# A change to a kernel

A Trainium2 kernel in raw Bass. Each change is traced through the code before it is run; then its result is given, and at the end why.

## The inputs

From the reference program:

~~~python
D_MODEL = 1024
BATCH = 1
SEQ = 256
DEPTH = 2
HEAD_DIM = 64
N_HEADS = D_MODEL // HEAD_DIM
D_FF = 4 * D_MODEL
DECAY_LORA = 64
AAA_LORA = 64
GATE_LORA = 160
N_SHIFT_MIX = 6
BLOCK_Q = 128
N_A_LAYERS = DEPTH // 2
N_B_LAYERS = DEPTH - N_A_LAYERS
NORM_EPS = 1e-6
GN_EPS = 64e-5
N_MIXERS = 2
NEG = -1e30
D_FF_2 = 4 * D_MODEL
RET_HEADS = 4
RET_DK = D_MODEL // RET_HEADS
RET_DV = 2 * RET_DK
RET_CHUNK = 128
RET_THETA = 10000.0
RET_IN = 2 * RET_HEADS * RET_DK + 2 * RET_HEADS * RET_DV
MOBA_HEADS = 8
MOBA_DH = D_MODEL // MOBA_HEADS
MOBA_BLOCK = 256
MOBA_TOPK = 3
MOBA_QCHUNK = 8
ROPE_THETA = 500000.0
ROPE_DIM = MOBA_DH // 4
MOBA_IN = 3 * MOBA_HEADS * MOBA_DH
_drawn_inputs = setup_inputs
def setup_inputs(seed=0):
    out = dict(first_inputs(seed))
    for name, value in second_inputs(seed + 1).items():
        if name != "x":
            out[name + "_2"] = value
    return out
def setup_inputs(seed=0):
    import zlib
    import numpy as np
    out = dict(_drawn_inputs(seed))
    spreads = {}
    factors = {'rwkv_w1': 8.0,
     'rwkv_w2': 8.0,
     'rwkv_a0': 2.977,
     'rwkv_a1': 3.052,
     'rwkv_a2': 3.171,
     'rwkv_k_k': 4.025,
     'rwkv_lnx_w': 2.787,
     'rwkv_lnx_b': 5.155,
     'kv_norm_g': 2.99,
     'k_norm_g': 5.84,
     'attn_norm_g': 5.918,
     'q_norm_g': 6.089,
     'ln_mlp_post_1_2': 2.787,
     'ln_mix_post_1_2': 2.904}
    for name, (base, spread) in spreads.items():
        noise = np.random.default_rng([zlib.crc32(name.encode()), seed]).standard_normal(out[name].shape)
        drawn = base * np.exp(spread * noise) if base else spread * noise
        out[name] = __import__('jax').numpy.asarray(drawn.astype(out[name].dtype))
    for name, factor in factors.items():
        out[name] = (out[name] * factor).astype(out[name].dtype)
    return out
~~~

## The kernel

This version passes the check below. Parts that the changes do not touch are left out, as marked.

~~~python
from contextlib import ExitStack
import numpy as np
import concourse.bass as bass
from concourse import mybir
F32 = mybir.dt.float32
F32R = mybir.dt.float32r
ACT = mybir.ActivationFunctionType
ALU = mybir.AluOpType
AXX = mybir.AxisListType.X
P = 128
D = 1024
T = 256
FF = 4096
MT = T // P
KT = D // P
RAW_RING, SPLIT_RING = 4, 2
UK, UN = 4, 512
# ... lines 18 to 83 left out
def constants():
# ... lines 85 to 99 left out
    h = np.arange(D) // HD
# ... lines 101 to 121 left out
def build(nc, a, out):
    with ExitStack() as ctx:
# ... lines 124 to 127 left out
        X = sb("X", [P, MT, D])
# ... lines 129 to 152 left out
        def gain(name, k):
            i = VECS.index(name)
# ... lines 155 to 160 left out
        post_ss = small[:, 8:12].rearrange("p (m n) -> p m n", m=2)
        post_ms, post_sd, post_rstd = small[:, 12:14], small[:, 14:16], small[:, 16:18]
        eps_col = small[:, 22:23]
        norm_v, norm_w = small[:, 24:26], small[:, 26:28]
# ... lines 165 to 168 left out
        XN, JUNK = at(4096, MT, D), at(6144, 2, UN)
# ... lines 170 to 178 left out
        w2s, a2s, g2a, g2b = at(10496, D), at(11520, D), at(12544, D), at(13568, D)
        QUARTER = GATE - P
        rT, kT, V, G = at(14592, KT, T), at(16640, KT, T), at(18688, MT, D), at(20736, MT, D)
# ... lines 182 to 190 left out
        Y = at(0, MT, D)
# ... lines 192 to 197 left out
        W = at(9264, D)
# ... lines 199 to 208 left out
        fK, fKP, fV, fQ = at(0, KT, T), at(8240, NH, T), at(12336, MT, D), at(14384, KT, T)
# ... lines 210 to 214 left out
        fO, fCAUSAL = at(22192, MT, D), at(7200, 384)
        rDEC, rCOS, rSIN = at(0, RET_H, T), at(1024, T), at(1280, T)
        rQ, rK = at(1536, RET_H, 2, T), at(7168, RET_H, 2, T)
        rV, rG = at(9216, MT, 2 * D), at(13312, MT, 2 * D)
# ... lines 219 to 221 left out
        POST = at(20224, 2, D)
# ... lines 223 to 225 left out
        mK, mV = at(7168, KT, T), at(9216, MT, D)
        mL, mE, mPT = at(11264, 2, 384), at(12032, 2, 384), at(12800, 2, 384)
        mO = at(13568, MT, D)
        raw_landed = [sem(f"raw_landed{i}") for i in range(RAW_RING)]
        hi_done, lo_done, unit_used = sem("hi_done"), sem("lo_done"), sem("unit_used")
# ... lines 231 to 241 left out
        row_ready, half_done = sem("row_ready"), sem("half_done")
        first_columns = sem("first_columns")
        differences, rate_weighted = sem("differences"), sem("rate_weighted")
        pss_done, pms_done, psd_done, ptmp_done = (sem(n) for n in (
            "pss_done", "pms_done", "psd_done", "ptmp_done"))
# ... lines 247 to 337 left out
        def _(act):
            done = [0]
            def hi_unit(u):
                act.wait_ge(raw_landed[u % RAW_RING], raw_full(u))
                for e in range(2):
                    ks = slice(e * UK // 2, (e + 1) * UK // 2)
                    if u >= SPLIT_RING:
                        act.wait_ge(unit_used, 2 * (u - SPLIT_RING) + e + 1)
# ... lines 346 to 364 left out
            def root(name):
                act.wait_ge(ms_done, ROOTS[name] + 1)
                act.activation(norm_sd, norm_v, ACT.Sqrt).then_inc(sd_done, 1)
            def norm_first():
# ... lines 369 to 371 left out
                act.activation(XM[0][:, 4:6].rearrange("p k t -> p (k t)"), X[:, 1, UN:D], ACT.Square,
# ... lines 373 to 375 left out
                for f in range(2):
                    s = slice(f * UN, (f + 1) * UN)
                    act.activation(XN[:, 1, s], X[:, 1, s], ACT.Copy, scale=norm_rstd[:, 1:2]).then_inc(xn_act, 1)
            def fetch(func, i=0):
                act.activation(small[:, i:i + 1], eps_col, func)
            def turn_hi(name, banks=None):
                i = TI[name]
                _, g, kt, _, half = TURNS[i]
                for b in banks or range(kt // 2):
                    act.wait_ge(turned, TURNED0[i] + b + 1)
                    if name == "attn":
                        act.wait_ge(turned_lo, SPLIT0[TI["kv"]] + b + 1)
                    src = bank_kt(turn_bank(name, b))
                    if g is None:
                        x = turn_slot(name, b)
                        act.activation(XH[:, x:x + 2], src, ACT.Copy).then_inc(turned_hi, 1)
                        continue
                    for j in range(2):
                        k = 2 * b + j
                        ins = act.activation(XH[:, half * KT + k], src[:, j], ACT.Copy, scale=gain(g, k))
                    ins.then_inc(turned_hi, 1)
            def read_chunk(name, n, put, ahead=False):
                g, kt = CHUNK0[name] + n, dict((q[0], q[1]) for q in GEMMS)[name]
                ue = U0[name] + (n + 1) * kt // UK
                hi_upto(ue + 1)
                act.wait_ge(unit_used, 2 * (ue))
                if ahead:
                    hi_upto(ue + 2)
                for j in range(2):
                    put(n, j, psum[(g % 2) * 2 + j]).then_inc(acc_read["act"], 1)
            def by_feature(dst):
                return lambda n, j, b: act.activation(
                    dst[:, 4 * n + 2 * j:4 * n + 2 * j + 2], b[:, :].rearrange("p (a t) -> p a t", a=2), ACT.Copy)
            def squared_and_scaled(dst, g):
                def put(n, j, b):
                    k = 4 * n + 2 * j
                    ins = act.activation(fSQ[:, k:k + 2], b[:, :].rearrange("p (a t) -> p a t", a=2), ACT.Square)
                    if n == 1 and j == 1:
                        ins.then_inc(sq_ready, 1)
                    for e in range(2):
                        ins = act.activation(dst[:, k + e], b[:, e * T:(e + 1) * T], ACT.Copy, scale=gain(g, k + e))
                    return ins
                return put
            def by_token_plain(dst):
                return lambda n, j, b: act.activation(dst[:, j, n * UN:(n + 1) * UN], b[:, :], ACT.Copy)
            def by_token(dst, func=ACT.Copy):
                return lambda n, j, b: act.activation(dst[:, j, n * UN:(n + 1) * UN], b[:, :], func,
                                                      scale=norm_rstd[:, j:j + 1])
            def mlp(i, after):
                b, name, t0 = U0[f"mlp{i}"], f"mlp{i}", 4 * MLP_STEPS * i
                def low_half(t):
                    if t % 4 < 3:
                        act.wait_ge(up_done, (t0 + t) // 4 * 3 + t % 4 + 1)
                    else:
                        act.wait_ge(unit_used, 2 * (b + (t - 3 if t > 3 else 2)))
                    if t0 + t >= 4:
                        act.wait_ge(up_sum, t0 + t - 3)
                    act.activation(UPL[:, t % 4], psum[up_bank(t)][:, T:2 * T], ACT.Copy).then_inc(up_low, 1)
                def hidden_hi(t):
                    act.wait_ge(square_done, t0 + t + 1)
                    act.activation(XH[:, KT + t % 8], HID[:, t % 4], ACT.Copy).then_inc(h_hi, 1)
                hi_upto(b + 2)
                for j in range(MLP_STEPS):
                    ua = b + (4 * j - 2 if j else 0)
                    hi_upto(ua + 3)
                    low_half(4 * j)
                    low_half(4 * j + 1)
                    low_half(4 * j + 2)
                    hi_upto(ua + 4)
                    low_half(4 * j + 3)
                    if 1 <= j <= 4:
                        square(name, j - 1)
                    hidden_hi(4 * j)
                    hidden_hi(4 * j + 1)
                    hidden_hi(4 * j + 2)
                    hidden_hi(4 * j + 3)
                    if j:
                        hi_upto(ua + 6)
                hi_upto(b + MLP_UNITS)
                if after:
                    hi_upto(b + MLP_UNITS + 1)
                    turn_hi(after, (0, 1))
                    hi_upto(b + MLP_UNITS + 2)
            def post_norm(i, u_of, bank0):
                order = squares_order(i)
                hi_upto(u_of(0) + 1)
                for q, (n, m) in enumerate(order):
                    if (q == 2 if i == 0 else q == 0) and i < 3:
                        hi_upto(u_of(1))
                        hi_upto(u_of(1) + 1)
                    if m == 0 and n:
                        act.wait_ge(half_done, i + 1)
                    else:
                        act.wait_ge(unit_used, 2 * (u_of(n)))
                    if i in (1, 2) and (n, m) == (0, 0):
                        act.wait_ge(ptmp_done, 4 * i + 1)
                    if n:
                        act.wait_ge(pss_done, 4 * i + order.index((0, m)) + 1)
                    act.activation(JUNK[:, m], psum[bank0 + 2 * n + m][:, :], ACT.Square,
# ... lines 475 to 482 stand in the diff
                act.wait_ge(sums_ms, i + 1)
                r = rn if i == 0 else frn
                act.activation(r, r, ACT.Sqrt).then_inc(sums_sd, 1)
            def head_exp(a0, h, L, E):
                act.wait_ge(maxed, a0 + h + 1)
                if h >= 2:
                    act.wait_ge(e_turned, a0 + h - 1)
                for m in range(MT):
                    c0, c1 = (0, P) if m == 0 else (P, 3 * P)
                    ins = act.activation(E[:, h % 2, c0:c1], L[:, h % 2, c0:c1], ACT.Exp,
                                         bias=att_nmax[:, h % 4, m:m + 1],
                                         accum_out=att_sum[:, h % 16, m:m + 1])
                ins.then_inc(expd, 1)
            def attention(a0, heads, L, E, PT, ring, name):
                for h in range(1, heads + 1):
                    if h < heads:
                        head_exp(a0, h, L, E)
                    if h >= 1:
                        g = h - 1
                        act.wait_ge(e_turned, a0 + g + 1)
                        if g >= ring:
                            act.wait_ge(av_prod, a0 + g - ring + 1)
                        act.activation(PT[:, g % ring], psum[2 + g % 2][:, 0:384], ACT.Copy).then_inc(pt_ready, 1)
            act.wait_ge(eps_ready, 1)
            fetch(ACT.Sqrt)
            norm_first()
            act.wait_ge(vecs_in, 16)
            def first_turned(b):
                act.wait_ge(turned, b + 1)
                for j in range(2):
                    k = 2 * b + j
                    ins = act.activation(hT[:, k], bank_kt(4 + b)[:, j], ACT.Copy, scale=gain("rwkv_norm_g", k))
                ins.then_inc(hT_ready, 1)
            def first_to_hi(b):
                act.wait_ge(first_mixed, b + 1)
                act.activation(XH[:, 2 * b:2 * b + 2], XM[0][:, 2 * b:2 * b + 2], ACT.Copy).then_inc(first_hi, 1)
            first_turned(0)
            hi_upto(1)
            first_to_hi(0)
            for b in range(1, 4):
                first_turned(b)
            hi_upto(2)
            for b in range(1, 4):
                first_to_hi(b)
            def mix_to_hi(order, half):
                act.wait_ge(mixed, order)
                act.activation(XH[:, half * KT:(half + 1) * KT], XM[order % 2], ACT.Copy).then_inc(mix_hi, 1)
            hi_upto(3)
            act.wait_ge(differences, 4)
            for k in range(KT):
                ins = act.activation(XA[:, k], xxT[:, k], ACT.Copy, scale=gain("mu4", k))
            ins.then_inc(rate_weighted, 1)
            read_chunk("k", 0, by_feature(kT))
            hi_upto(4)
            mix_to_hi(2, 1)
            read_chunk("k", 1, by_feature(kT))
            hi_upto(6)
            act.wait_ge(lora1, 2)
            for q, (dst, func) in enumerate(((tw, ACT.Tanh), (ta, ACT.Copy))):
                for e in range(2):
                    ins = act.activation(dst[e * LORA:(e + 1) * LORA, :], psum[4][q * LORA:(q + 1) * LORA, 0:T], func)
                ins.then_inc(lora1_act, 1)
            mix_to_hi(4, 0)
            read_chunk("v", 0, by_token_plain(V))
            def low_rank_out(q, dst, bias):
                for b in range(4):
                    act.wait_ge(lora2, 4 * q + b + 1)
                    for j in range(2):
                        ins = act.activation(dst[:, 2 * b + j], bank_kt(4 + b)[:, j], ACT.Sigmoid,
                                             bias=gain(bias, 2 * b + j))
                    ins.then_inc(lora2_read, 1)
            act.wait_ge(mixed, 5)
            low_rank_out(0, sT, "w0")
            act.wait_ge(prepared, 1)
            head_squares(0, KKR)
            hi_upto(U0["v"] + 4)
            act.wait_ge(lora1, 3)
            act.wait_ge(lora2_read, 4)
            act.wait_ge(mix_lo, 2)
            act.activation(lwT, sT, ACT.Copy, scale=-float(np.exp(-0.5))).then_inc(lw_ready, 1)
# ... lines 563 to 573 left out
            act.activation(E2, Lx, ACT.Exp, scale=-1.0).then_inc(exps_ready, 1)
# ... lines 575 to 579 left out
            for p in range(KT):
                ins = act.activation(sqT[:, p], aT[:, p], ACT.Identity, scale=gain("k_a", p), bias=key_rest[:, p:p + 1])
# ... lines 582 to 604 left out
            def norm_root(r):
                act.wait_ge(gn_ms, r + 1)
                act.activation(gn_var, gn_var, ACT.Sqrt).then_inc(gn_sd, 1)
# ... lines 608 to 610 left out
            for c in range(2):
# ... lines 612 to 635 left out
                for f in range(2):
                    act.wait_ge(t12_prod, 2 * c + f + 1)
                    act.activation(PM[c][0:HD, f], psum[6 + f][0:HD, :].rearrange("p (h s) -> p h s", h=KT),
                                   ACT.Copy, scale=-1.0).then_inc(t12_ready, 1)
# ... lines 640 to 644 left out
                for g in range(4):
# ... lines 646 to 649 left out
                    act.activation(SR[g % 2], psum[4][:, 0:256], ACT.Copy, scale=-1.0).then_inc(rhs_ready, 1)
# ... lines 651 to 685 left out
            fetch(ACT.Sqrt)
# ... lines 687 to 698 left out
            act.activation(fl[0:NH, :], fl[0:NH, :], ACT.Exp, scale=-1.0).then_inc(f_abs, 1)
            act.wait_ge(f_abs, 2)
            act.activation(fl[0:NH, :], fl[0:NH, :], ACT.Ln, bias=1.0).then_inc(f_ln, 1)
# ... lines 702 to 715 left out
            fetch(ACT.Sqrt)
# ... lines 717 to 734 left out
            def head_root(h):
                act.wait_ge(ret_ms, h + 1)
                act.activation(ret_sums[:, 2 * h:2 * h + 2], ret_sums[:, 2 * h:2 * h + 2], ACT.Sqrt).then_inc(ret_sd, 1)
# ... lines 738 to 743 left out
            fetch(ACT.Sqrt)
# ... lines 745 to 748 left out
            fetch(ACT.Sqrt, 28)
# ... lines 750 to 759 left out
            fetch(ACT.Sqrt, 30)
# ... lines 761 to 789 left out
            fetch(ACT.Sqrt)
# ... lines 791 to 798 left out
        def _(dve):
            done = [0]
            steps = [0]
            def step(ins):
                steps[0] += 1
                ins.then_inc(dve_step, 1)
                dve.wait_ge(dve_step, steps[0])
# ... lines 806 to 819 left out
            def stats(name):
                n = NORM0[TI[name]]
                dve.wait_ge(ss_done, 4 * (n + 1))
                step(dve.tensor_tensor(norm_ms, norm_ss[:, :, 0], norm_ss[:, :, 1], ALU.add))
                last = dve.tensor_scalar(norm_v, norm_ms, 1.0 / D, NORM_EPS, ALU.mult, ALU.add)
# ... lines 825 to 827 left out
                else:
                    step(last)
                if name in ("mlp0", "mlp1"):
                    last = dve.reciprocal(norm_w, norm_v)
                elif name in ("mlp2", "mlp3"):
                    last = dve.scalar_tensor_tensor(norm_w, norm_v, NORM_EPS, norm_v, ALU.mult, ALU.mult)
                else:
                    if name == "kv":
                        dve.tensor_scalar(norm_w, norm_v, HD * NORM_EPS, None, ALU.mult)
                    dve.wait_ge(sd_done, ROOTS[name] + 1)
                    last = dve.reciprocal(norm_rstd, norm_sd)
                last.then_inc(rstd_done, 1)
                dve.wait_ge(rstd_done, n + 1)
            def norm_first():
                dve.wait_ge(x_in[2], 16)
                step(dve.tensor_tensor(XN[:, 0, UN:D], X[:, 0, UN:D], X[:, 0, UN:D], ALU.mult))
                dve.tensor_reduce(norm_ss[:, 0, 1:2], XN[:, 0, UN:D], AXX, ALU.add).then_inc(ss_done, 1)
                stats("rwkv")
                for f in range(2):
                    s = slice(f * UN, (f + 1) * UN)
                    dve.tensor_scalar(XN[:, 0, s], X[:, 0, s], norm_rstd[:, 0:1], None, ALU.mult).then_inc(xn_ready, 1)
            def turn_lo(name, banks=None):
                i = TI[name]
                _, g, kt, _, half = TURNS[i]
                for b in banks or range(kt // 2):
                    dve.wait_ge(turned_hi, SPLIT0[i] + b + 1)
                    src = bank_kt(turn_bank(name, b))
                    k = turn_slot(name, b)
                    if g is None:
                        dve.tensor_tensor(XL[:, k:k + 2], src, XH[:, k:k + 2].bitcast(F32), ALU.subtract)\
                            .then_inc(turned_lo, 1)
                        continue
                    for j in range(2):
                        ins = dve.scalar_tensor_tensor(XL[:, k + j], src[:, j], gain(g, 2 * b + j),
                                                       XH[:, k + j].bitcast(F32), ALU.mult, ALU.subtract)
                    ins.then_inc(turned_lo, 1)
            def residual_chunks(name, after):
                for n in range(2):
                    g = CHUNK0[name] + n
                    ue = U0[name] + 3 + n
                    lo_upto(ue + 1)
                    if n:
                        turn_lo(after, (0, 1))
                    dve.wait_ge(unit_used, 2 * (ue))
                    for m in range(MT):
                        x = X[:, m, n * UN:(n + 1) * UN]
                        dve.tensor_tensor(x, x, psum[(g % 2) * 2 + m][:, :], ALU.add).then_inc(residual, 1)
            def mlp(i, after):
                b, name, t0 = U0[f"mlp{i}"], f"mlp{i}", 4 * MLP_STEPS * i
                def hidden(t):
                    dve.wait_ge(up_low, t0 + t + 1)
                    dve.tensor_tensor(UPZ[:, t % 2], psum[up_bank(t)][:, 0:T], UPL[:, t % 4], ALU.add)\
                        .then_inc(up_sum, 1)
                    dve.wait_ge(up_sum, t0 + t + 1)
                    dve.scalar_tensor_tensor(HID[:, t % 4], UPZ[:, t % 2], 0.0, UPZ[:, t % 2], ALU.max, ALU.mult)\
                        .then_inc(square_done, 1)
                def hidden_lo(t):
                    dve.wait_ge(h_hi, t0 + t + 1)
                    dve.tensor_tensor(XL[:, KT + t % 8], HID[:, t % 4], XH[:, KT + t % 8].bitcast(F32), ALU.subtract)\
                        .then_inc(h_lo, 1)
                lo_upto(b + 2)
                for j in range(MLP_STEPS):
                    ua = b + (4 * j - 2 if j else 0)
                    lo_upto(ua + 3)
                    hidden(4 * j)
                    hidden(4 * j + 1)
                    hidden(4 * j + 2)
                    lo_upto(ua + 4)
                    hidden(4 * j + 3)
                    for f in range(UK):
                        hidden_lo(4 * j + f)
                    if j:
                        lo_upto(ua + 6)
                    if j == 5:
                        stats(name)
                lo_upto(b + MLP_UNITS)
                if after:
                    for n in range(2):
                        if n:
                            lo_upto(b + MLP_UNITS + 1)
                            turn_lo(after, (0, 1))
                        dve.wait_ge(unit_used, 2 * (b + MLP_UNITS - 1 + n))
                        for m in range(MT):
                            x = X[:, m, n * UN:(n + 1) * UN]
                            dve.scalar_tensor_tensor(x, psum[2 + 2 * n + m][:, :], norm_w[:, m:m + 1], x,
                                                     ALU.mult, ALU.add).then_inc(residual, 1)
                    lo_upto(b + MLP_UNITS + 2)
                    turn_lo(after, (2, 3))
            def post_norm(i, ue, bank0, row):
                if i % 2 == 0:
# ... lines 918 to 963 stand in the diff
                dve.tensor_scalar(r, psum[bank][:, 0:T], scale, eps, ALU.mult, ALU.add).then_inc(sums_ms, 1)
            def head_inverses(i):
                r = rn if i == 0 else frn
                dve.wait_ge(sums_sd, i + 1)
                if i == 0:
                    step(dve.tensor_scalar(r, r, 1e-12, None, ALU.max))
                dve.reciprocal(r, r).then_inc(rn_ready, 1)
            def head_sums(i, scale, eps):
                head_means(i, scale, eps)
                head_inverses(i)
            def att_norm(a0, g, dh, O):
                per = 512 // (MT * dh)
                h0, h1 = g * per, (g + 1) * per
                dve.wait_ge(expd, a0 + h1)
                s = att_sum[:, h0:h1]
                step(dve.reciprocal(s, s))
                dve.wait_ge(av_prod, a0 + h1)
                src = psum[6 + g % 2][:, :].rearrange("p (h m d) -> p m h d", h=per, m=MT)
                for m in range(MT):
                    ins = dve.tensor_tensor(
                        O[:, m, h0 * dh:h1 * dh].rearrange("p (h d) -> p h d", h=per), src[:, m],
                        s[:, :, m:m + 1].broadcast_to((P, per, dh)), ALU.mult)
                ins.then_inc(att_out, 1)
            def attention(a0, heads, scale, L, CAUSAL, dh, O, name):
                per = 512 // (MT * dh)
                for h in range(heads + 4):
                    if h < heads:
                        dve.wait_ge(logits, a0 + h + 1)
                        if h >= 2:
                            dve.wait_ge(expd, a0 + h - 1)
                        dve.scalar_tensor_tensor(L[:, h % 2], psum[h % 2][:, 0:384], scale, CAUSAL,
                                                 ALU.mult, ALU.add).then_inc(masked, 1)
                        dve.wait_ge(masked, a0 + h + 1)
                        for m in range(MT):
                            c0, c1 = (0, P) if m == 0 else (P, 3 * P)
                            ins = dve.tensor_reduce(att_nmax[:, h % 4, m:m + 1], L[:, h % 2, c0:c1], AXX, ALU.max,
                                                    negate=True)
                        ins.then_inc(maxed, 1)
                    g = h - 4
                    if 0 <= g < heads - 1 and g % per == per - 1:
                        att_norm(a0, g // per, dh, O)
                turn_lo(name, (0, 1))
                att_norm(a0, 3, dh, O)
                lo_upto(U0[name] + 3)
                turn_lo(name, (2, 3))
            dve.memset(eps_col, NORM_EPS).then_inc(eps_ready, 1)
            norm_first()
            def mix_tiles(order, mu, ks):
                for k in ks:
                    ins = dve.scalar_tensor_tensor(XM[order % 2][:, k], xxT[:, k], gain(f"mu{mu}", k), hT[:, k],
                                                   ALU.mult, ALU.add)
                return ins
            def mix(order, mu):
                mix_tiles(order, mu, range(KT)).then_inc(mixed, 1)
            def mix_to_lo(j, order, half):
                dve.wait_ge(mix_hi, j)
                s = slice(half * KT, (half + 1) * KT)
                dve.tensor_tensor(XL[:, s], XM[order % 2], XH[:, s].bitcast(F32), ALU.subtract).then_inc(mix_lo, 1)
            def first_to_lo(b):
                dve.wait_ge(first_hi, b + 1)
                s = slice(2 * b, 2 * b + 2)
                dve.tensor_tensor(XL[:, s], XM[0][:, s], XH[:, s].bitcast(F32), ALU.subtract).then_inc(first_lo, 1)
            for b in range(4):
                s = slice(2 * b, 2 * b + 2)
                dve.wait_ge(hT_ready, b + 1)
                dve.tensor_tensor(xxT[:, s, 1:T], hT[:, s, 0:T - 1], hT[:, s, 1:T], ALU.subtract)
                dve.tensor_scalar(xxT[:, s, 0:1], hT[:, s, 0:1], -1.0, None, ALU.mult).then_inc(differences, 1)
                dve.wait_ge(differences, b + 1)
                mix_tiles(0, 2, range(2 * b, 2 * b + 2)).then_inc(first_mixed, 1)
                if b == 0:
                    lo_upto(1)
                    first_to_lo(0)
                if b == 2:
                    first_to_lo(1)
                    lo_upto(2)
                    first_to_lo(2)
            first_to_lo(3)
            mix_tiles(1, 1, range(2))
            lo_upto(3)
            mix_tiles(1, 1, range(2, KT)).then_inc(mixed, 1)
# ... lines 1044 to 1047 left out
            dve.tensor_tensor(XA, XA, hT, ALU.add).then_inc(mixed, 1)
# ... lines 1049 to 1058 left out
            dve.tensor_scalar(key_rest, vecs[:, VECS.index("k_a"), :], -1.0, 1.0, ALU.mult, ALU.add).then_inc(rest_ready, 1)
# ... lines 1060 to 1068 left out
            step(dve.memset(ones, 1.0))
            lw16 = lwT.rearrange("p k (c t) -> p (k c) t", c=2)
            for q in range(2 * KT):
                ins = dve.tensor_tensor_scan(Lx[:, q, 1:LW], ones, lw16[:, q], 0.0, ALU.mult, ALU.add)
            step(ins)
            Lc = Lx.rearrange("p (k c) t -> p k c t", c=2)
            step(dve.tensor_copy(mids, Lx[:, :, HD:HD + 1]))
            mid2 = mids.rearrange("p (k c) o -> p k (c o)", c=2)
            step(dve.tensor_tensor(state_scale, Lc[:, :, 0, P], mid2[:, :, 0], ALU.subtract))
            step(dve.tensor_tensor(state_scale, state_scale, mid2[:, :, 1], ALU.add))
# ... lines 1079 to 1094 left out
            step(dve.tensor_tensor(aT, kkT, aT, ALU.mult))
# ... lines 1096 to 1106 left out
            def prepare(c):
# ... lines 1108 to 1110 left out
                for f in range(2):
                    dve.wait_ge(turn_prod, 2 * c + f + 1)
                    step(dve.tensor_tensor(TI_[:, f], bank8(6 + f), eight(0), ALU.mult))
                    dve.tensor_tensor(TI_[:, f], TI_[:, f], eight(1), ALU.add).then_inc(ti_ready, 1)
# ... lines 1115 to 1151 left out
            def group_norm(r, part):
                y2 = Y[:, r // 2, (r % 2) * UN:(r % 2 + 1) * UN]
                y = y2.rearrange("p (h d) -> p h d", h=8)
                if part == 0:
                    dve.wait_ge(y_ready, 2 * r + 2)
                    step(dve.tensor_reduce(gn_mean, y, AXX, ALU.add))
                    step(dve.tensor_scalar(gn_mean, gn_mean, 1.0 / HD, None, ALU.mult))
                elif part == 1:
                    dve.tensor_tensor(y, y, gn_mean.unsqueeze(2).broadcast_to((P, 8, HD)), ALU.subtract)\
                        .then_inc(y_centred, 1)
                elif part == 2:
                    dve.wait_ge(y_squared, r + 1)
                    step(dve.tensor_reduce(gn_var, YQS[r].rearrange("p (h d) -> p h d", h=8), AXX, ALU.add))
                    dve.tensor_scalar(gn_var, gn_var, 1.0 / HD, GN_EPS, ALU.mult, ALU.add).then_inc(gn_ms, 1)
                elif part == 3:
                    dve.wait_ge(gn_sd, r + 1)
                    step(dve.reciprocal(gn_var, gn_var))
                    step(dve.tensor_tensor(y, y, gn_var.unsqueeze(2).broadcast_to((P, 8, HD)), ALU.mult))
                elif part == 4:
                    dve.wait_ge(gate_ready, r + 1)
                    step(dve.tensor_tensor(y2, y2, G[:, r // 2, (r % 2) * UN:(r % 2 + 1) * UN], ALU.mult))
                else:
                    v = W[:, (r % 2) * UN:(r % 2 + 1) * UN] if r >= 2 else V[:, 0, r * UN:(r + 1) * UN]
                    dve.tensor_tensor(y2, y2, v, ALU.add)\
# ... lines 1176 to 1259 left out
            step(dve.tensor_copy(fc[0:NH, :], psum[5][0:NH, T:2 * T]))
            step(dve.tensor_tensor(fz[0:NH, :], psum[5][0:NH, 0:T], fc[0:NH, :], ALU.add))
            step(dve.tensor_tensor(fz[0:NH, :], psum[6][0:NH, 0:T], fz[0:NH, :], ALU.mult))
            dve.tensor_scalar(fz[0:NH, :], fz[0:NH, :], fbias[0:NH, :], None, ALU.add).then_inc(f_z, 1)
# ... lines 1264 to 1269 left out
            step(dve.scalar_tensor_tensor(fz[0:NH, :], fz[0:NH, :], 0.0, fl[0:NH, :], ALU.min, ALU.subtract))
            step(dve.memset(fl, 1.0))
            step(dve.tensor_tensor_scan(fc[0:NH, :], fl[0:NH, :], fz[0:NH, :], 0.0, ALU.mult, ALU.add))
# ... lines 1273 to 1289 left out
            step(dve.tensor_tensor(rSIN, psum[6][:, 0:T], rSIN, ALU.mult))
            cos2 = rCOS.unsqueeze(1).broadcast_to((P, 2, T))
            sin2 = rSIN.unsqueeze(1).broadcast_to((P, 2, T))
            for i, (name, dst) in enumerate((("rq", rQ), ("rk", rK))):
                for n in range(2):
                    g = CHUNK0[name] + n
                    ue = U0[name] + 2 * (n + 1)
                    lo_upto(ue + 1)
                    dve.wait_ge(unit_used, 2 * (ue))
                    for j in range(2):
# ... lines 1300 to 1306 left out
                        dve.tensor_tensor(dst[:, h, 1], rB[s][:, 0], rA[s][:, 1], ALU.add).then_inc(rotated, 1)
                        if j == 0:
                            lo_upto(ue + 2)
# ... lines 1310 to 1317 left out
            def head_mean(h):
                dve.wait_ge(ret_ss, 2 * h + 2)
                q = ret_sums[:, 2 * h:2 * h + 2]
                dve.tensor_scalar(q, q, 1.0 / RET_DV, NORM_EPS, ALU.mult, ALU.add).then_inc(ret_ms, 1)
            def head_norm(h):
                q = ret_sums[:, 2 * h:2 * h + 2]
                dve.wait_ge(ret_sd, h + 1)
                step(dve.reciprocal(q, q))
# ... lines 1326 to 1368 left out
            step(dve.tensor_tensor(mSIN, psum[6][:, 0:T], mSIN, ALU.mult))
            dve.wait_ge(rope_zeroed, 1)
            cos2, sin2 = (v.unsqueeze(1).broadcast_to((P, 2, T)) for v in (mCOS, mSIN))
            def read_turned(name, dst, n):
                g, ue = CHUNK0[name] + n, U0[name] + 2 * (n + 1)
                lo_upto(ue + 1)
                dve.wait_ge(unit_used, 2 * (ue))
                for j in range(2):
# ... lines 1377 to 1382 left out
                    dve.tensor_tensor(x[both], x[both], tmp[both], ALU.add).then_inc(roped, 1)
                    if j == 0:
                        lo_upto(ue + 2)
# ... lines 1386 to 1398 left out
        def _(pool):
# ... lines 1400 to 1415 left out
            def gate(r):
# ... lines 1417 to 1428 left out
                pool.tensor_tensor(w, w, LNROW[:, 1, cols], ALU.add).then_inc(pool_step, 1)
# ... lines 1430 to 1486 left out
        def _(pe):
# ... lines 1488 to 1509 left out
            def feed_by_rows(name):
                for m in range(MT):
                    if m == 0:
                        pe.wait_ge(residual, RESIDUALS[name] - 2)
                    for b in range(2):
                        if m and b == 0:
                            pe.wait_ge(first_columns, FEEDS.index(name) - 5)
# ... lines 1517 to 1548 left out
            def chunk(name, n, form, half=0, kts=KT, ready=None, by_rows=False, mids=(), parts=None):
# ... lines 1550 to 1553 left out
                for kg in range(kts // UK):
# ... lines 1555 to 1559 left out
                    for k in range(UK):
# ... lines 1561 to 1568 left out
                        if parts:
                            if k % 2 == 0:
                                pe.wait_ge(lo_done, 2 * u + k // 2 + 1)
                                pair_by_parts(parts, kt // 2, [
# ... lines 1573 to 1575 left out
                                    for e in range(2) for f in range(UK)]).then_inc(unit_used, 1)
# ... lines 1577 to 1592 left out
                        if k % 2:
                            ins.then_inc(unit_used, 1)
                    if by_rows and kg == kts // UK - 1:
                        pe.wait_ge(lo_done, 2 * u + 2)
                        for m in range(MT):
# ... lines 1598 to 1602 left out
                            ins.then_inc(unit_used if m else half_done, 2 if m else 1)
# ... lines 1604 to 1609 left out
            def mlp(i, after):
                b, name, t0 = U0[f"mlp{i}"], f"mlp{i}", 4 * MLP_STEPS * i
                def up(u, j, kg):
                    for k2 in range(0, UK, 2):
                        kt = kg * UK + k2
                        pe.wait_ge(lo_done, 2 * u + k2 // 2 + 1)
                        if j == 0 and kt == 0 and i >= 2:
# ... lines 1617 to 1630 left out
                            ins.then_inc(unit_used, 1)
# ... lines 1632 to 1634 left out
                        for f in range(UK):
# ... lines 1636 to 1648 left out
                            if f == UK - 1:
                                ins.then_inc(unit_used, 1)
                            elif kt + 2 == KT:
                                ins.then_inc(up_done, 1)
                def down(u, n, j):
# ... lines 1654 to 1657 left out
                    for q in range(UK * MT):
# ... lines 1659 to 1666 left out
                        if by_rows and q == UK - 1:
                            ins.then_inc(half_done, 1)
                        if not by_rows and m and k % 2:
                            ins.then_inc(unit_used, 1)
                    if by_rows:
                        ins.then_inc(unit_used, 2)
# ... lines 1673 to 1681 left out
            def head_sums(i, sq):
# ... lines 1683 to 1687 left out
                if i:
                    pe.wait_ge(rstd_done, NORM0[TI["kv"]] + 1)
                    for m in range(MT):
                        ins = pe.matmul(psum[4][:, m * P:(m + 1) * P], norm_w[:, m:m + 1].broadcast_to((P, P)),
# ... lines 1692 to 1711 left out
            def attention(a0, heads, dh, q_of, k_of, E, PT, V_, name, O):
# ... lines 1713 to 1725 left out
                for h in range(heads + 3):
# ... lines 1727 to 1745 left out
                    elif g >= 0 and g % 2:
# ... lines 1747 to 1850 left out
            def r_tiles():
                g = CHUNK0["r"] + 1
                pe.wait_ge(acc_read["act"], READ_COUNT[g - 2][1])
                for kt in range(KT):
# ... lines 1855 to 1861 left out
                    if k % 2:
                        ins.then_inc(unit_used, 1)
# ... lines 1864 to 2023 left out
            def both_columns(name, ready, ahead, after=None):
                for kg in range(2):
                    for n in range(2):
# ... lines 2027 to 2030 left out
                        if kg == 0 and n == 0:
                            for b in range(2):
# ... lines 2033 to 2044 left out
                                ins.then_inc(unit_used, 1)
                            continue
                        for q in range(UK * MT):
# ... lines 2048 to 2060 left out
                            if by_rows and q == UK - 1:
                                ins.then_inc(half_done, 1)
                            if not by_rows and m and k % 2:
                                ins.then_inc(unit_used, 1)
                        if by_rows:
                            ins.then_inc(unit_used, 2)
# ... lines 2067 to 2197 left out
def laid_out(i):
    f = {k: np.asarray(v) for k, v in i.items()}
    o = {"x": f["x"].reshape(MT, P, D).transpose(1, 0, 2)}
# ... lines 2201 to 2210 left out
    o |= {n: rows[n].reshape(1, D) for n in ROWS}
# ... lines 2212 to 2214 left out
    o["wf"] = by_partition(np.concatenate([f["kv_w"][:, 2 * D::2], f["kv_w"][:, 2 * D + 1::2]], 1))
    o["f_bias"] = np.concatenate([f["kv_f_bias"].reshape(-1)[::2], f["kv_f_bias"].reshape(-1)[1::2]]).reshape(NH, 1)
    cols = np.arange(D).reshape(RET_H, P, 2).transpose(0, 2, 1).reshape(-1)
    ret, mo = f["w_in_0_2"], f["w_in_1_2"]
    w = {"r": f["rwkv_w_rkv"][0, 0], "k": f["rwkv_w_rkv"][0, 1], "v": f["rwkv_w_rkv"][0, 2],
         "rwo": f["rwkv_w_o"][0], "fk": f["kv_w"][:, :D], "fv": f["kv_w"][:, D:2 * D],
         "fq": f["attn_w_q"][0], "fo": f["attn_w_o"][0],
         "rq": ret[:, :D][:, cols], "rk": ret[:, D:2 * D][:, cols], "rv": ret[:, 2 * D:4 * D], "rg": ret[:, 4 * D:],
         "reo": f["w_out_0_2"], "mq": mo[:, :D], "mk": mo[:, D:2 * D], "mv": mo[:, 2 * D:], "mo": f["w_out_1_2"]}
# ... lines 2224 to 2230 left out
def kernel(**inputs):
# ... lines 2232 to 2237 left out
    out = nc.dram_tensor("out", (1, T, D), F32, kind="ExternalOutput").ap()
    build(nc, a, out)
    return run_bass_kernel_spmd(nc, [arrays], core_ids=[0]).results[0]["out"]
~~~

## The check

Each version is built for the chip and then run in the instruction-level simulator with its race detector on. The run must end, and the outputs must be finite and agree with the reference within bounds. A version can fail by a data race, a semaphore race, a deadlock, NaN or inf, wrong values, a read of memory that it has not written, or a refusal by the build. The simulator fills memory that was never written with NaN and refuses most reads of bytes that still belong to an earlier tile. The race detector takes semaphore waits and drains, with what follows from them, as order. Queue order serves between TensorE's matmuls and transposes, except in the row-tile case below; on another engine it does not order a compute instruction's write after an earlier compute instruction's read, whatever the distance. It also counts as data races, when nothing orders them, two engines on one PSUM bank and 32-partition quadrant, reads included; two matmuls from different row tiles of one tiling mode into one bank and quadrant; and two Pool instructions in which different Q7 cores both read or both write the same 16 partitions, the cores being counted from each operand's start partition. A wait on an engine's compute instruction covers its earlier compute instructions. Most reads of SBUF or PSUM bytes last written under another tensor's name are refused, padding included.

## Change 1, to the kernel above

~~~diff
--- before.py
+++ after.py
@@ -475,8 +475,9 @@
                                    accum_out=post_ss[:, m, n:n + 1]).then_inc(pss_done, 1)
                     if n:
                         act.wait_ge(pms_done, 2 * i + m + 1)
-                        act.activation(post_sd[:, m:m + 1], post_ms[:, m:m + 1], ACT.Sqrt, scale=1.0 / D,
-                                       bias=norm_w[:, m:m + 1] if i % 2 else eps_col).then_inc(psd_done, 1)
+                        act.wait_ge(pss_done, 4 * i + q + 1)
+                        act.activation(post_sd[:, m:m + 1], post_ss[:, m, 1:2], ACT.Sqrt, scale=1.0 / D,
+                                       bias=post_ms[:, m:m + 1]).then_inc(psd_done, 1)
             def head_squares(i, src):
                 act.activation(KKSQ if i == 0 else fSQ, src, ACT.Square).then_inc(sq_ready, 1)
             def head_roots(i):
@@ -918,46 +919,43 @@
                     dve.wait_ge(post_in, 16 * (i + 2))
                 order = squares_order(i)
                 def gained(n, m):
-                    if i in (1, 2) and n == 0 and m == 0:
+                    if n == 0 and i in (1, 2):
                         dve.wait_ge(unit_used, 2 * (ue - 1))
+                    elif n == 0:
+                        dve.wait_ge(pss_done, 4 * i + order.index((n, m)) + 1)
+                    elif m == 0:
+                        dve.wait_ge(half_done, i + 1)
                     else:
-                        dve.wait_ge(pss_done, 4 * i + order.index((n, m)) + 1)
+                        dve.wait_ge(unit_used, 2 * ue)
                     dve.tensor_tensor(PTMP[:, n, m], psum[bank0 + 2 * n + m][:, :], POST[:, row, n * UN:(n + 1) * UN],
                                       ALU.mult).then_inc(ptmp_done, 1)
                 lo_upto(ue)
-                gained(0, 0)
-                if i in (0, 3):
-                    gained(0, 1)
+                for m in range(MT):
+                    gained(0, m)
                 if i < 3:
                     lo_upto(ue + 1)
                 for m in range(MT):
-                    dve.wait_ge(pss_done, 4 * i + order.index((1, m)) + 1)
-                    dve.tensor_tensor(post_ms[:, m:m + 1], post_ss[:, m, 0:1], post_ss[:, m, 1:2], ALU.add)\
+                    dve.wait_ge(pss_done, 4 * i + order.index((0, m)) + 1)
+                    dve.scalar_tensor_tensor(post_ms[:, m:m + 1], post_ss[:, m, 0:1], 1.0 / D,
+                                             norm_w[:, m:m + 1] if i % 2 else eps_col, ALU.mult, ALU.add)\
                         .then_inc(pms_done, 1)
+                    gained(1, m)
+                    dve.wait_ge(psd_done, 2 * i + m + 1)
+                    step(dve.reciprocal(post_rstd[:, m:m + 1], post_sd[:, m:m + 1]))
+                    dve.wait_ge(ptmp_done, 4 * i + 3 + m)
                     if m and i < 3:
-                        dve.wait_ge(psd_done, 2 * i + m + 1)
-                        step(dve.reciprocal(post_rstd[:, m:m + 1], post_sd[:, m:m + 1]))
-                        dve.wait_ge(ptmp_done, 4 * i + (2 if i == 0 else 3))
                         for h, signal in enumerate((first_columns, residual)):
                             s = slice(h * T, (h + 1) * T)
                             dve.scalar_tensor_tensor(X[:, m, s], PTMP[:, 0, m, s], post_rstd[:, m:m + 1], X[:, m, s],
                                                      ALU.mult, ALU.add).then_inc(signal, 1)
-                        gained(1, m)
-                        dve.wait_ge(ptmp_done, 4 * i + 4)
                         x = X[:, m, UN:D]
                         dve.scalar_tensor_tensor(x, PTMP[:, 1, m], post_rstd[:, m:m + 1], x, ALU.mult, ALU.add)\
                             .then_inc(residual, 1)
                         continue
-                    gained(1, m)
-                    dve.wait_ge(psd_done, 2 * i + m + 1)
-                    step(dve.reciprocal(post_rstd[:, m:m + 1], post_sd[:, m:m + 1]))
-                    dve.wait_ge(ptmp_done, 4 * i + (3 + m if i in (0, 3) else 2 + 2 * m))
                     for n in range(2):
                         x = X[:, m, n * UN:(n + 1) * UN]
                         dve.scalar_tensor_tensor(x, PTMP[:, n, m], post_rstd[:, m:m + 1], x, ALU.mult, ALU.add)\
                             .then_inc(residual, 1)
-                    if m == 0 and i in (1, 2):
-                        gained(0, 1)
             def head_means(i, scale, eps):
                 r, bank = (rn, 2) if i == 0 else (frn, 4)
                 dve.wait_ge(sums_ready, i + 1)
~~~

### Trace

1. The diff, hunk by hunk.
   - ACT `post_norm`, the `if n:` branch: adds `act.wait_ge(pss_done, 4 * i + q + 1)`. The Sqrt now reads `post_ss[:, m, 1:2]` with bias `post_ms[:, m:m + 1]`, where it read `post_ms` with bias `norm_w` or `eps_col`.
   - DVE `gained`: new wait selection by `(n, m)` and `i`, on `unit_used`, `pss_done` or `half_done`. It reads `psum[bank0 + 2n + m]` and `POST`, and writes `PTMP`.
   - DVE opening: `gained(0, 0)` and `gained(0, 1)` are now issued up front for every `i`.
   - DVE `m` loop: waits for the square of `(0, m)` instead of `(1, m)`. `post_ms` becomes `post_ss[:, m, 0]/D` plus `norm_w` or `eps_col`. `gained(1, m)`, the reciprocal and the wait `ptmp_done >= 4i+3+m` move to the front of the loop for all cases.
   - Tail: the late `gained(0, 1)` for `i in (1, 2)` is removed.

2. Arithmetic of the root. Before, sqrt((s0+s1)/D + eps). Now `post_ms = s0/D + eps`, and the Sqrt computes `s1 * (1/D) + post_ms`. The value is the same up to rounding. An ACTIVATE may take a per-partition bias operand, and `scalar_tensor_tensor` with three [P, 1] SBUF operands in `small` has ordinary shapes. Legal.

3. Who writes `post_ss[:, m, 1]` before the Sqrt? ACT's own Square, through `accum_out`, in the same trip `q`. The added wait `pss_done >= 4i + q + 1` covers it: four squares per `i`, with `q` the position in `order`. `post_ms` is covered by `pms_done >= 2i + m + 1`. Both reads close.

4. Does the `m` loop deadlock? Take i = 0, m = 0.
   - DVE waits `pss_done >= index((0,0)) + 1`, posts `pms_done` = 1, then runs `gained(1, 0)` after `half_done >= 1`, and waits `psd_done >= 1`.
   - ACT, at `(1, 0)`, waits `half_done >= 1` and `pss_done` for `(0, 0)`, squares, waits `pms_done >= 1`, and posts `psd_done`. No cycle there.
   - `ptmp_done` counts (0,0) = 1, (0,1) = 2, (1,0) = 3, (1,1) = 4. The wait `4i + 3 + m` asks 3 and 4, which are met.
   - For m = 1, DVE waits `unit_used >= 2 * ue`, posted by PE's `ins.then_inc(unit_used if m else half_done, 2 if m else 1)` at m = 1. ACT waits `2 * u_of(1)` for the same square.
   - For i = 1, ACT at `(0, 0)` waits `ptmp_done >= 5`, which `gained(0, 0)` supplies after `unit_used >= 2 * (ue - 1)`. The counts run on with no loop visible. `squares_order` is left out, but the waits look up its positions. No deadlock appears.

5. Which order holds between ACT and DVE on a `(1, m)` bank? Both engines read `psum[bank0 + 2 + m][:, :]`: ACT in `act.activation(JUNK[:, m], psum[bank0 + 2 * n + m][:, :], ACT.Square, ...)`, DVE in `dve.tensor_tensor(PTMP[:, n, m], psum[bank0 + 2 * n + m][:, :], ...)`. The Trainium skill's PSUM page says that ScalarE and VectorE on one bank and quadrant collide, reads against reads included. The question is whether some wait separates them.
   - Before the change, DVE waited `pss_done >= 4i + order.index((1, m)) + 1`, which means the ACT square had finished.
   - Now, at i = 0, m = 0, DVE's waits ahead of `gained(1, 0)` are `pss_done` for `(0, 0)` and `half_done >= 1`. The ACT square at `(1, 0)` is itself behind `half_done >= 1` and `pss_done` for `(0, 0)`. Both are released by the same two events.
   - ACT after DVE? ACT's square waits on neither `ptmp_done` (only for `i in (1, 2)` at `(0, 0)`) nor `pms_done`; that wait comes after the square.
   - DVE after ACT? `psd_done >= 1` does follow the square, but DVE takes that wait after `gained(1, 0)` has been issued.
   - So nothing orders the two reads in either direction. They share all 128 partitions of the bank.

6. The same at m = 1: DVE waits `unit_used >= 2 * ue` and `pss_done` for `(0, 1)`. ACT waits `unit_used >= 2 * u_of(1)` and `pss_done` for `(0, 1)`. Having passed `psd_done` for m = 0, DVE knows only that ACT's `(1, 0)` square and root are over. If `order` puts `(1, 1)` last, its square is still unordered with `gained(1, 1)`. A second unordered pair, same cause.

7. The `(0, m)` banks.
   - For i = 0 and 3, `gained(0, m)` waits for `pss_done` of `(0, m)`, so DVE follows ACT. This closes.
   - For i = 1 and 2, `(0, 0)`: ACT waits `ptmp_done >= 4i + 1`, so ACT follows DVE. This closes.
   - For i = 1 and 2, `(0, 1)`: `gained(0, 1)` now waits only `unit_used >= 2 * (ue - 1)`, while ACT's `(0, 1)` square has just a `unit_used` wait and no `ptmp_done` wait of its own. `ptmp_done >= 4i + 1` covers `gained(0, 0)` alone; covering the later instruction would need 4i + 2. ACT may read `bank0 + 1` while DVE reads it. If `order` placed `(1, 0)` ahead of `(0, 1)`, the `pms_done >= 2i + 1` wait after that square would cover both earlier `gained` calls, so this pair depends on the omitted `squares_order`.

8. `PTMP` and `X`. The X updates read `PTMP[:, 0, m]` and `PTMP[:, 1, m]` behind `ptmp_done >= 4i + 3 + m`. At m = 0 that is 3, which covers (0,0), (0,1) and (1,0). The reciprocal is held by `step`, whose wait precedes the use of `post_rstd`. These close. `first_columns` and `residual` keep their counts: the m = 1 branch still posts one `first_columns` and two `residual`, m = 0 two `residual`.

9. Weighing. The arithmetic, the counts and the new operands hold, and no wait is unsatisfiable. The fault met first is at i = 0: ACT's Square and DVE's multiply both read `psum[bank0 + 2]` with only shared predecessors, and this independence holds for either order of the squares. The `(1, 1)` pair and, for i = 1 and 2, possibly the `(0, 1)` pair come after it. The check counts reads by two engines on one bank and quadrant as a data race, so the forecast is a PSUM bank conflict reported by the race detector.

Verdict before the run: it fails with a data race (chance of passing: 4 in 100).

### Result

The version failed with a data race.

~~~text
PsumBankConflict: PSUM bank conflict (core 0): Activation READ(bank2) and the earlier DVE READ(bank2) both use PSUM bank 2, partitions 0-31, and nothing orders them: the earlier instruction is DVE instruction #966 and engine Activation is only synchronized with DVE instructions through #960.
Prior Instruction I-4850 : DVE TensorTensor wait:S[half_done]>=1 out=[dt.float32@arena_set+23296:[[24320, 128], [1, 512]]] in=[dt.float32@bank2_set:[[512, 128], [1, 512]], dt.float32@arena_set+20736:[[24320, 128], [1, 512]]] op=AluOpType.mult  update:S[ptmp_done]++1
Current Instruction I-2115 : ACT Activation wait:S[pss_done]>=1 out=[dt.float32@arena_set+6144:[[24320, 128], [1, 512]], dt.float32@small_set+9:[[128, 128], [1, 1]]] in=[dt.float32@bank2_set:[[512, 128], [1, 512]], 0, 1, 0] func=ActivationFunctionType.Square  update:S[pss_done]++1
~~~

## Trying a fix

Step 5 found this fault: on bank 2, DVE #966 waits half_done>=1, while ACT's Square is synchronized with DVE only through #960. Steps 6 and 7 name its siblings. ACT must finish each (1, m) square first; for (0, 1), i in (1, 2), DVE must finish first.

~~~diff
--- before.py
+++ after.py
@@ -468,6 +468,6 @@
                     else:
                         act.wait_ge(unit_used, 2 * (u_of(n)))
-                    if i in (1, 2) and (n, m) == (0, 0):
-                        act.wait_ge(ptmp_done, 4 * i + 1)
+                    if i in (1, 2) and n == 0:
+                        act.wait_ge(ptmp_done, 4 * i + m + 1)
                     if n:
                         act.wait_ge(pss_done, 4 * i + order.index((0, m)) + 1)
@@ -922,10 +922,6 @@
                     if n == 0 and i in (1, 2):
                         dve.wait_ge(unit_used, 2 * (ue - 1))
-                    elif n == 0:
+                    else:
                         dve.wait_ge(pss_done, 4 * i + order.index((n, m)) + 1)
-                    elif m == 0:
-                        dve.wait_ge(half_done, i + 1)
-                    else:
-                        dve.wait_ge(unit_used, 2 * ue)
                     dve.tensor_tensor(PTMP[:, n, m], psum[bank0 + 2 * n + m][:, :], POST[:, row, n * UN:(n + 1) * UN],
                                       ALU.mult).then_inc(ptmp_done, 1)
~~~

Each shared bank now has one order: multiply after square, except column 0 at i = 1 and 2, where the square follows. No cycle appears: `pms_done` is posted before `gained(1, m)` waits, and both early multiplies need only `unit_used`. The early half mean and fused root stay. The remaining risk is a left-out PE or ACT wait that relied on the old `ptmp_done` sequence or on DVE reading bank (0, 1) last; that seems modest. Chance of passing: 84 in 100.

The patched version passed the check.

The run confirms the two orders together, not on a chip and neither hunk alone. The patch cures the race. It keeps the early half mean and fused root, but gives up the `half_done` and `unit_used` waits for `(1, m)`, so that multiply again follows its square. "ACT must finish each (1, m) square first" is too strong: with the `half_done` and `unit_used` waits kept in DVE, ACT waiting on `ptmp_done` at `4 * i + 3 + m` before that square would also order them. "Both early multiplies need only `unit_used`" holds for i = 1 and 2 alone. At i = 0 and 3 `gained(0, 1)` waits `pss_done` for `(0, 1)` ahead of the first `pms_done`, so the absence of a cycle there needs the `(0, 1)` square to come before `(1, 0)` in the left-out `squares_order`; the passing run bears that out. Whether `(0, 1)` needed its hunk rests on the left-out `squares_order`.

## Why change 1 failed

Rule: two engines may not use one PSUM bank and quadrant at once, reads included. The check and the Trainium skill's PSUM page agree.

Before the change, `gained(1, m)` stood behind `pss_done >= 4 * i + order.index((1, m)) + 1`, so DVE read after the Square.

A chip is exposed too: that page measured overlapping ScalarE and VectorE reads of one bank and quadrant as `PSUM_COLLISION`, status 1004, with mostly wrong data. Harm needs overlap in time, which the shared release makes likely; not run.

The trace in hindsight. Step 5 decided it. Its list of DVE waits ahead of `gained(1, 0)` is short: at i = 0 the opening `gained(0, 1)` also waits `pss_done` for `(0, 1)`. Step 9's claim that the independence holds for either order of the squares is therefore false. With `(1, 0)` ahead of `(0, 1)`, the version would deadlock, since ACT's root at `(1, 0)` waits for a `pms_done` that DVE posts only after that wait. In the run DVE passed it before the `(1, 0)` Square ran, so `(0, 1)` comes first at i = 0. Step 4's chain for i = 0 leaves out the same wait, so its "No cycle there" was not shown without that order.

Step 6's `(1, 1)` pair follows from the printed waits but is not in the message; the restored `pss_done` wait closes it in the patched version.

Step 7's `(0, 1)` pair for i = 1 and 2 rested on the left-out `squares_order`, and no run settles it. The patched version orders it regardless, with ACT waiting `ptmp_done >= 4 * i + 2`.

The failing run stopped at the conflict, so step 4's claim of no deadlock is confirmed only for the patched version, with its own waits.

To carry over. When a change swaps a wait on another engine's PSUM read for a wait on the producing matmul, check that something else still orders the two readers of that bank: two reads by ScalarE and VectorE collide as well.
